# A change to a kernel

A Trainium2 kernel in raw Bass. Each change is traced through the code before it is run; then its result is given, and at the end why.

## The inputs

From the reference program:

~~~python
D_MODEL = 1024
BATCH = 1
SEQ = 512
DEPTH = 1
CHUNK = 64
N_META = 16
Q_BLOCK = 128
HEAD_DIM = 64
H_SB = 8
H_DIFF = 4
D_SB = H_SB * HEAD_DIM
D_DIFF = H_DIFF * 2 * HEAD_DIM
D_MIX = D_SB + D_DIFF
D_IN = 3 * D_SB + 3 * D_DIFF
N_BUCKETS = 32
MAX_DISTANCE = 128
N_EXPERTS = 32
TOP_K = 4
D_FF = D_MODEL
SWIGLU_ALPHA = 1.702
SWIGLU_LIMIT = 7.0
EXPERT_BLOCK = 128
NORM_EPS = 1e-6
SUBLN_EPS = 1e-5
NEG_BIG = -1e30
kernel_name = "hymba_stickbreak_diffattn_gptoss_moe"
_drawn_inputs = setup_inputs
def setup_inputs(seed: int = 0) -> dict:
    key = jax.random.key(seed)
    ks = jax.random.split(key, 20)
    f32 = jnp.float32
    nrm = lambda k, shape, s: jax.random.normal(k, shape, f32) * s
    return {
        "x": nrm(ks[0], (BATCH, SEQ, D_MODEL), 1.0),
        "meta_tokens": nrm(ks[1], (N_META, D_MODEL), 1.0),
        "rel_bias": nrm(ks[2], (N_BUCKETS, H_DIFF), 0.3),
        "attn_norm": 1.0 + nrm(ks[3], (DEPTH, D_MODEL), 0.02),
        "w_in": nrm(ks[4], (DEPTH, D_MODEL, D_IN), D_MODEL ** -0.5),
        "w_out": nrm(ks[5], (DEPTH, D_MIX, D_MODEL), D_MIX ** -0.5),
        "lambda_q1": nrm(ks[6], (DEPTH, HEAD_DIM), 0.1),
        "lambda_k1": nrm(ks[7], (DEPTH, HEAD_DIM), 0.1),
        "lambda_q2": nrm(ks[8], (DEPTH, HEAD_DIM), 0.1),
        "lambda_k2": nrm(ks[9], (DEPTH, HEAD_DIM), 0.1),
        "subln_gain": 1.0 + nrm(ks[10], (DEPTH, 2 * HEAD_DIM), 0.02),
        "ffn_norm": 1.0 + nrm(ks[11], (DEPTH, D_MODEL), 0.02),
        "w_router": nrm(ks[12], (DEPTH, D_MODEL, N_EXPERTS), D_MODEL ** -0.5),
        "b_router": nrm(ks[13], (DEPTH, N_EXPERTS), 0.01),
        "w1": nrm(ks[14], (DEPTH, N_EXPERTS, D_MODEL, 2 * D_FF), D_MODEL ** -0.5),
        "b1": nrm(ks[15], (DEPTH, N_EXPERTS, 2 * D_FF), 0.01),
        "w2": nrm(ks[16], (DEPTH, N_EXPERTS, D_FF, D_MODEL), D_FF ** -0.5),
        "b2": nrm(ks[17], (DEPTH, N_EXPERTS, D_MODEL), 0.01),
        "final_norm": 1.0 + nrm(ks[18], (D_MODEL,), 0.02),
    }
def setup_inputs(seed=0):
    import zlib
    import numpy as np
    out = dict(_drawn_inputs(seed))
    spreads = {}
    factors = {'lambda_k2': 4.229, 'b1': 8.0, 'b2': 8.0, 'final_norm': 2.905}
    for name, (base, spread) in spreads.items():
        noise = np.random.default_rng([zlib.crc32(name.encode()), seed]).standard_normal(out[name].shape)
        drawn = base * np.exp(spread * noise) if base else spread * noise
        out[name] = __import__('jax').numpy.asarray(drawn.astype(out[name].dtype))
    for name, factor in factors.items():
        out[name] = (out[name] * factor).astype(out[name].dtype)
    return out
~~~

## The kernel

This version passes the check below. Parts that the changes do not touch are left out, as marked.

~~~python
import numpy as np
import concourse.bass as bass
from concourse import mybir
from contextlib import ExitStack
F32 = mybir.dt.float32
BF16 = mybir.dt.bfloat16
I32 = mybir.dt.int32
U32 = mybir.dt.uint32
ACT = mybir.ActivationFunctionType
ALU = mybir.AluOpType
AX = mybir.AxisListType
P = 128
D = 1024
KT = D // P
T = 512
TT = T // P
META = 16
NKEY = META + T
HD = 64
HS, HF = 8, 4
NE, TOPK = 32, 4
SLOTS = 32
Q = P // SLOTS
QD = D // Q
# ... lines 25 to 28 left out
CH = 8192
# ... lines 30 to 87 left out
        self.eng, self.sem, self.n = eng, sem, 0
# ... lines 89 to 92 left out
def build(nc, I, out):
    ctx = ExitStack()
    with ctx:
        def sb(name, shape, dt=F32):
            return ctx.enter_context(nc.sbuf_tensor("sb_" + name, shape, dt))
        def sem(name):
            return ctx.enter_context(nc.semaphore(name))
        btab = nc.dram_tensor("btab", [HF, P, NREL], F32, kind="Internal")
        xfd = nc.dram_tensor("xfd", [Q * T + P, QD], F32, kind="Internal").ap()
        acc = nc.dram_tensor("accd", [T + SLOTS, D], F32, kind="Internal").ap()
        def token_tile(table, t):
            return table[Q * P * t:Q * P * (t + 1), :].rearrange("(p c) n -> p (c n)", c=Q)
        arena = sb("arena", [P, 6 * CH])
        def slot(i):
            return arena[:, i * CH:(i + 1) * CH].rearrange("p (h k n) -> p h k n", h=2, k=KT)
        def w1t(par):
            return arena[:, 3 * par * CH:(3 * par + 2) * CH].rearrange("p (k n) -> p k n", k=KT)
        def w2t(par):
            return arena[:, (3 * par + 2) * CH:(3 * par + 3) * CH].rearrange("p (k n) -> p k n", k=KT)
        stick = arena[:, 0:CH]
# ... lines 113 to 118 left out
        dif = arena[:, CH:2 * CH]
        scb = [dif[:, 2 * i * NKEY:2 * (i + 1) * NKEY].rearrange("p (s n) -> p s n", s=2) for i in range(4)]
        ofs = 8 * NKEY
# ... lines 122 to 133 left out
        ofs += 2 * HF * META
        assert ofs <= CH
        fgain = arena[:, 0:D]
# ... lines 137 to 142 stand in the diff
        o += 4 * T
        qd = arena[:, o:o + 4 * T].rearrange("p (f q) -> p f q", f=4)
        o += 4 * T
        zmask = [arena[:, o + i * ZW:o + (i + 1) * ZW] for i in range(2)]
        assert o + 2 * ZW <= 4 * CH
        res = arena[:, 4 * CH - TT * D:4 * CH].rearrange("p (t d) -> p t d", t=TT)
        o = 4 * CH
        h = arena[:, o:o + TT * D].rearrange("p (t d) -> p t d", t=TT)
        kT = arena[:, o:o + KT * NKEY].rearrange("p (f n) -> p f n", f=KT)
        o += KT * NKEY
        nT = arena[:, o:o + KT * NKEY].rearrange("p (k n) -> p k n", k=KT)
        mixT = arena[:, o:o + HF * T].rearrange("p (k n) -> p k n", k=HF)
        cstage = arena[:, o:o + NCB]
        o += KT * NKEY
        vreg = arena[:, o:o + 5 * D]
        v = vreg.rearrange("p (t d) -> p t d", t=5)
        o += 5 * D
        bias = arena[:, o:o + HF * NKEY].rearrange("p (h c) -> p h c", h=HF)
        bchunk = arena[0:NE, o:o + D]
        mid = arena[0:NE, o + D:o + D + D // 2].bitcast(BF16)
        o += HF * NKEY
        left = arena[:, o:6 * CH]
        gain = vreg[:, 0:D]
        stage = [vreg[:, D:2 * D], vreg[:, 2 * D:3 * D]]
        stT = [vreg[:, (3 + i) * D:(4 + i) * D].rearrange("p (k n) -> p k n", k=KT) for i in range(2)]
        mx = vreg[0:META, 3 * D:4 * D]
        wr = left[:, 0:KT * NE].rearrange("p (k e) -> p k e", k=KT)
# ... lines 170 to 173 left out
        e4 = left[:, 332:336]
        oh = left[:, 336:464].rearrange("p (k e) -> p k e", k=TOPK)
        ohg = left[:, 464:592].rearrange("p (k e) -> p k e", k=TOPK)
# ... lines 177 to 182 stand in the diff
        def pairs(rows, j):
            return rows.rearrange("p (n j) -> p j n", j=2)[:, j, :]
        xg = [work[:, 0:QD], work[:, QD:2 * QD]]
        xT = turned(2 * QD)
        gat = [work[:, 3 * QD:4 * QD], work[:, 4 * QD:5 * QD]]
        actT = turned(5 * QD)
        yb = [work[b * SLOTS:(b + 1) * SLOTS, 6 * QD:10 * QD] for b in range(2)]
# ... lines 190 to 215 left out
        cin = hot[:, 64 + P // 2:64 + P // 2 + NG // 2].bitcast(BF16)
        keyd, onesf, junk = (hot[:, 192 + i * NE:192 + (i + 1) * NE] for i in range(3))
        assert o + 2 * NREL <= 5 * 512
# ... lines 219 to 225 stand in the diff
        rk = sb("rk", [P, TT, NE])
        slots = sb("slots", [P, TT, P], BF16)
        selb = sb("selb", [P, 2, SLOTS], BF16)
        egf = sb("egf", [P, NG])
        b64 = sb("b64", [P, NG])
        gates = sb("gates", [P, NG])
        sidx = sb("sidx", [P, NG], I32)
        etab = sb("etab", [1, NG], I32)
        btabi = sb("btabi", [1, NE], I32)
        ptab = sb("ptab", [1, NG - 2], I32)
        order = sb("order", [1, NE], I32)
        gidx = sb("gidx", [P, 2], I32)
        sidc = sb("sidc", [P, 2], I32)
        c6 = sb("c6", [P, 9])
        sm = sb("sm", [P, 50])
        ss, rs, rinv, ntop = sm[:, 0:5], sm[:, 5:13], sm[:, 13:18], sm[:, 18:19]
        gcol, nlam, lsum, tot = sm[:, 22:23], sm[:, 23:24], sm[:, 24:26], sm[:, 26:27]
        nm, nx, ny, eps6, eps5 = sm[:, 29:33], sm[:, 33:34], sm[:, 34:35], sm[:, 35:36], sm[:, 38:39]
        ones1 = sm[:, 39:40]
        nx5, ny5 = sm[:, 40:45], sm[:, 45:50]
        PS = ctx.enter_context(nc.psum_tensor("PS", [P, 8, 512], F32))
        PF = PS[:, :, :].rearrange("p b n -> p (b n)")
        ca_in, cb_in, gain_in, meta_in = sem("ca_in"), sem("cb_in"), sem("gain_in"), sem("meta_in")
        x_in = [sem(f"x_in{t}") for t in range(TT)]
# ... lines 250 to 252 left out
        btab_out, bias_in, bch_in = sem("btab_out"), sem("bias_in"), sem("bch_in")
# ... lines 254 to 273 left out
        lg_done, e4_in, e4_ready, msk_ready = sem("lg_done"), sem("e4_in"), sem("e4_ready"), sem("msk_ready")
        rank_done, nb_ready, bs_done, cmp_ready = sem("rank_done"), sem("nb_ready"), sem("bs_done"), sem("cmp_ready")
        tab_done, tab_ready = sem("tab_done"), sem("tab_ready")
        code_ready, codes_done, place_ready, places_done = (sem("code_ready"), sem("codes_done"), sem("place_ready"),
# ... lines 278 to 283 stand in the diff
                                                         sem("list_step"), sem("list_ready"))
        xg_in = [sem("xg_in0"), sem("xg_in1")]
        xT_done, xT_ready, sel_ready = sem("xT_done"), sem("xT_ready"), sem("sel_ready")
        up_done, y_done = sem("up_done"), sem("y_done")
# ... lines 288 to 290 left out
        acc_in, fin_sq, fin_ready, out_out = sem("acc_in"), sem("fin_sq"), sem("fin_ready"), sem("out_out")
        fin_gain, fin_root, fin_odd = sem("fin_gain"), sem("fin_root"), sem("fin_odd")
# ... lines 293 to 300 left out
        PSTEPS = KT * (len(units) - EARLY)
# ... lines 302 to 311 left out
        def w1v(e, c):
            return I["w1"][e, c * QD:(c + 1) * QD, :].rearrange("(p j) n -> p j n", j=2)
        def w2v(e, c):
            return I["w2"][e, 2 * c * QD:2 * (c + 1) * QD, :].rearrange("(c p j) n -> p c j n", c=2, j=2)
# ... lines 316 to 318 left out
        def _(sp):
            sp.dma_start(mx, I["meta_tokens"]).then_inc(meta_in, 16)
            sp.dma_start(gain, I["attn_norm"].to_broadcast([P, D])).then_inc(gain_in, 16)
            for t in range(TT):
                sp.dma_start(h[:, t, :], I["x"][t * P:(t + 1) * P, :]).then_inc(x_in[t], 16)
            sp.dma_start(gcol, I["subln_gain"].rearrange("a p -> p a")).then_inc(lam_in, 16)
            for j, n in enumerate(("lambda_q1", "lambda_k1", "lambda_q2", "lambda_k2")):
                sp.dma_start(lamv[:, j, :], I[n].to_broadcast([P, HD])).then_inc(lam_in, 16)
            for g in range(6):
                sp.dma_start(slot(g // 2)[:, g % 2], I["w_in"][:, g * 512:(g + 1) * 512]
# ... lines 329 to 333 left out
            sp.dma_start(bias, bass.AP(btab, REL0 - META - (T - P), [[NREL - 1, P], [P * NREL, HF], [1, NKEY]]))\
                .then_inc(bias_in, 16)
            def wo_load(n):
                sp.dma_start(wo[:, n], I["w_out"][:, n * 512:(n + 1) * 512]
# ... lines 338 to 343 left out
            for t in range(TT):
                sp.dma_start(res[:, t, :], I["x"][t * P:(t + 1) * P, :]).then_inc(x_in[t], 16)
# ... lines 346 to 349 left out
            sp.dma_start(wr, I["w_router"].rearrange("(k p) e -> p k e", p=P)).then_inc(rout_in, 16)
            sp.dma_start(br, I["b_router"].to_broadcast([P, NE])).then_inc(rout_in, 16)
            sp.wait_ge(o_done, HF * TT)
            sp.dma_start(gain, I["ffn_norm"].to_broadcast([P, D])).then_inc(gain_in, 16)
# ... lines 354 to 367 left out
            sp.dma_start(acc[T:T + SLOTS, :], res[0:SLOTS, 0, :]).then_inc(h_out, 16)
            sp.dma_start(xfd[Q * T:Q * T + P, :], stage[1][:, 0:QD]).then_inc(xf_out[TT - 1], 16)
            for c in range(2):
                sp.dma_start(w2d(0, c), w2v(0, c)).then_inc(w2_full[0][c], 16)
            sp.wait_ge(h_out, 16 * (TT + 1))
            for t in range(TT):
                sp.wait_ge(xf_out[t], 32 if t == TT - 1 else 16)
            sp.wait_ge(tab_ready, 1)
            sp.wait_ge(xg_in[0], 16)
            w1_load(1, 1)
            w1_load(1, 3)
            for c in range(2):
                sp.dma_start(w2d(1, c), w2v(1, c)).then_inc(w2_full[1][c], 16)
            with sp.Fori(1, NE // 2) as i:
                for par in range(2):
                    e = sp.value_load(order[0:1, bass.ds(2 * i + par, 1)], min_val=0, max_val=NE - 1)
                    last = sp.value_load(btabi[0:1, bass.ds(2 * i + (par - 2), 1)], min_val=1, max_val=MAXBLK)
                    for c in range(4):
                        sp.wait_ge(w1_read, 4 * last + c)
                        sp.dma_start(w1t(par)[:, 2 * c:2 * c + 2, :],
                                     I["w1"][bass.ds(e, 1), c * QD:(c + 1) * QD, :]
                                     .rearrange("e (p j) n -> p (e j) n", j=2)).then_inc(w1_full[par][c], 16)
                    for c in range(2):
                        sp.wait_ge(w2_read if c == 0 else y_done, last)
                        sp.dma_start(w2d(par, c),
                                     I["w2"][bass.ds(e, 1), 2 * c * QD:2 * (c + 1) * QD, :]
# ... lines 394 to 399 stand in the diff
                sp.dma_start(fh[:, t, :], acc[t * P:(t + 1) * P, :]).then_inc(x_in[t], 16)
            for t in range(TT):
                sp.wait_ge(fin_odd if t % 2 else fin_ready, t // 2 + 1)
                sp.dma_start(out[t * P:(t + 1) * P, :], fg[:, t, :]).then_inc(out_out, 16)
            sp.wait_ge(out_out, 16 * TT)
        @block.gpsimd
        def _(pool):
            step = Steps(pool, pool_step)
            pool.dma_start(cstage, I["cb"]).then_inc(cb_in, 16)
            zero = Steps(pool, zeros_ready)
            zero(nc.gpsimd.memset(arena[:, 3 * CH + 8 * T:3 * CH + 8 * T + 2 * ZW], 0.0))
            pool.wait_ge(consts_ready, 2)
            for half, tiles in enumerate(HALVES):
                for s in range(2):
                    for end in (WID[tiles[0]], HW):
# ... lines 415 to 423 stand in the diff
                step(nc.gpsimd.tensor_tensor(bchunk, bchunk, low[:, cols], ALU.subtract))
                step(nc.gpsimd.tensor_copy(mid, bchunk))
                step(nc.gpsimd.tensor_copy(ball[NE:2 * NE, cols], mid))
                step(nc.gpsimd.tensor_tensor(bchunk, bchunk, mid, ALU.subtract))
                step(nc.gpsimd.tensor_copy(ball[2 * NE:3 * NE, cols], bchunk))
            nc.gpsimd.memset(ones1, 1.0).then_inc(ball_ready, 1)
            pool.wait_ge(ball_ready, 1)
            pool.wait_ge(bias_in, 16)
            nc.gpsimd.memset(bias[0:HD, :, NKEY - HD:NKEY], -NEG).then_inc(masked, 1)
# ... lines 433 to 438 left out
            def gather(n, b):
# ... lines 440 to 442 left out
                nc.gpsimd.tensor_tensor(sm[:, 36:37], ones1, ones1, ALU.mult).then_inc(gather_turn, 1)
                pool.indirect_dma_start(out=xg[b], out_offset=None, in_=xfd, in_offset=bass.IndirectOffsetOnAxis(
                    ap=gidx[:, b:b + 1], axis=0)).then_inc(xg_in[b], 16)
            def scatter(n, b):
                pool.wait_ge(scatter_turn, n + 1)
                pool.wait_ge(y_ready, 5 * n + 5)
                nc.gpsimd.tensor_tensor(sm[:, 37:38], ones1, ones1, ALU.mult).then_inc(scatter_turn, 1)
                pool.indirect_dma_start(out=acc, out_offset=bass.IndirectOffsetOnAxis(
                    ap=sidc[0:SLOTS, b:b + 1], axis=0), in_=yb[b], in_offset=None,
                    compute_op=ALU.add).then_inc(y_out, 16)
# ... lines 453 to 462 left out
            nc.gpsimd.tensor_tensor(sm[:, 37:38], ones1, ones1, ALU.mult).then_inc(scatter_turn, 1)
            nc.gpsimd.tensor_tensor(sm[:, 21:22], ones1, ones1, ALU.mult).then_inc(added, 2)
            scatter(0, 0)
            with pool.Fori(0, MAXBLK // 2) as i:
                for b in range(2):
                    g = 2 * i + (1 + b)
                    with pool.If(g < nb):
# ... lines 470 to 473 left out
                        nc.gpsimd.tensor_tensor(sm[:, 21:22], ones1, ones1, ALU.mult).then_inc(added, 1)
# ... lines 475 to 480 left out
        def _(act):
# ... lines 482 to 487 left out
            act.dma_start(ca[:, :], I["ca"]).then_inc(ca_in, 16)
            act.dma_start(ct, I["ct"]).then_inc(ca_in, 16)
            act.dma_start(hot, I["hot"]).then_inc(hot_in, 16)
            act.dma_start(rs[0:NE, 0:HF], I["rel_bias"]).then_inc(hot_in, 16)
            srcs = [mx] + [h[:, t, :] for t in range(TT)]
            def nT_copy(i):
# ... lines 494 to 497 left out
                act.activation(nT[:, :, c0:c0 + rows].rearrange("p (b k) n -> p b k n", b=2),
                               PS[:, s:s + 2, :].rearrange("p b (k n) -> p b k n", k=4)[:, :, :, 0:rows],
                               ACT.Copy).then_inc(nT_ready, 1)
            act.wait_ge(eps_ready, 3)
            for i in range(5):
                rows = META if i == 0 else P
                act.wait_ge(meta_in if i == 0 else x_in[i - 1], 16)
                if i == 4:
                    act.wait_ge(ss_done, 1)
                act.activation(PS[0:rows, 2 * (i % 4):2 * (i % 4) + 2, :],
                               srcs[i].rearrange("p (b n) -> p b n", b=2), ACT.Square,
                               accum_out=ss[0:rows, i:i + 1]).then_inc(ss_done, 1)
# ... lines 510 to 513 left out
            def query_copies(u0, u1):
                for u in range(u0, u1):
# ... lines 516 to 519 left out
                    if g == 0:
                        act.activation(qs[:, f, :], PS[:, banks[u][0], :], ACT.Copy).then_inc(q_ready, 1)
# ... lines 522 to 547 left out
            for r in range(ROUNDS):
# ... lines 549 to 554 left out
                act.activation(wTx[:, 0:4, :], turned(5 * r), ACT.Copy).then_inc(wa_ready, 1)
# ... lines 556 to 560 left out
                act.activation(wTx[:, 4:6, :], turned(5 * r + 1)[:, 0:2, :], ACT.Copy).then_inc(wa_ready, 1)
# ... lines 562 to 567 left out
                act.activation(wTm[0:META, :, :], turned(5 * r + 3)[0:META, :, :], ACT.Copy).then_inc(wa_ready, 1)
                act.wait_ge(pv_done, r + 1)
                low, high = sorted(HALVES[r % 2])
                act.activation(qs[:, r // 2, :].rearrange("p (t q) -> p t q", q=P)[:, low:high + 1:high - low, :],
                               turned(5 * r + 4)[:, 0:2, :], ACT.Copy).then_inc(stick_ready, 1)
            query_copies(done, len(units))
            def diff_exp(i):
                w = META + P * (i % TT + 1)
                act.wait_ge(sc_ready, 2 * i + 2)
                for s in range(2):
                    sc = scb[i % 4][:, s, 0:w]
                    act.activation(sc, sc, ACT.Exp, scale=-1.0, bias=nmd[:, i % 4, s:s + 1],
                                   accum_out=rsd[:, i % 4, s:s + 1]).then_inc(p_ready, 1)
            def diff_copies(i):
                t = i % TT
                act.wait_ge(aT_done, i + 1)
                act.activation(aTb[i % 2][:, 0:t + 1, :],
                               PS[:, 4, 0:(t + 1) * P].rearrange("p (b q) -> p b q", q=P),
                               ACT.Copy).then_inc(aTx_ready, 1)
            def diff_squares(i):
# ... lines 588 to 590 left out
                act.activation(osq, oall[:, i, :], ACT.Square,
                               accum_out=ssd[:, i:i + 1]).then_inc(osq_done, 1)
            act.wait_ge(lo_done, 2)
            act.activation(losc, PS[:, 5, 0:2 * HF * META], ACT.Copy).then_inc(lo_ready, 1)
# ... lines 595 to 603 left out
            def token_norm(t):
# ... lines 605 to 608 left out
                act.activation(stage[t % 2], res[:, t, :], ACT.Square, accum_out=ss[:, t:t + 1])\
                    .then_inc(hsq_done, 1)
                act.wait_ge(hsq_done, t + 1)
                rsqrt(ss[:, t:t + 1], rinv[:, t:t + 1], D, eps6)
            for t in range(TT):
# ... lines 614 to 618 left out
                act.activation(stT[t % 2].rearrange("p (b k) n -> p b k n", b=2),
                               PS[:, 4:6, :].rearrange("p b (k n) -> p b k n", k=4),
                               ACT.Copy).then_inc(xfT_ready, 1)
# ... lines 622 to 624 left out
                act.activation(e4, v8[:, 0:TOPK], ACT.Exp, bias=ntop[:, 0:1], accum_out=tot)\
                    .then_inc(e4_ready, 1)
            def xT_copy(n, b):
                act.wait_ge(xT_done, n + 1)
                act.activation(xT, PS[:, 7, 0:QD].rearrange("p (j n) -> p j n", j=2), ACT.Copy)\
                    .then_inc(xT_ready, 1)
            def sigmoid(n, b):
                act.wait_ge(gat_ready, n + 1)
# ... lines 633 to 638 stand in the diff
            with act.Fori(0, (MAXBLK + 1) // 2) as i:
                for b in range(2):
                    g = 2 * i + b
                    with act.If(g < nb):
                        act.preload_act_table(ACT.Sigmoid)
                        act.wait_ge(actT_done, g + 1)
                        act.activation(actT, PS[:, 6, 0:QD].rearrange("p (j n) -> p j n", j=2), ACT.Copy)\
                            .then_inc(actT_ready, 1)
                        with act.If(g + 1 < nb):
                            sigmoid(g + 1, 1 - b)
                        act.nop()
# ... lines 650 to 659 stand in the diff
                act.wait_ge(fin_root, u // 2 + 1)
                act.activation(fg[:, u + 1, :], fg[:, u + 1, :], ACT.Copy, scale=rinv[:, u + 1:u + 2])\
                    .then_inc(fin_odd, 1)
        @block.vector
        def _(dve):
# ... lines 665 to 667 left out
            nc.vector.memset(ss, 1.0).then_inc(eps_ready, 1)
            nc.vector.memset(tot, 1.0).then_inc(w1_read, 3)
            def rsqrt(src, y, n, eps, ready, count):
                rows = slice(0, src.shape[0])
                dve.wait_ge(ready, count)
                step(nc.vector.tensor_scalar(nx[rows], src, 1.0 / n, eps, ALU.mult, ALU.add))
                step(nc.vector.tensor_scalar(ny[rows], y, y, nx[rows], ALU.mult, ALU.mult))
                step(nc.vector.tensor_scalar(ny[rows], ny[rows], -0.5, 1.5, ALU.mult, ALU.add))
                step(nc.vector.tensor_tensor(y, y, ny[rows], ALU.mult))
            def rsqrt_units(src, y, nx, ny, n, eps, ready, count):
                dve.wait_ge(ready, count)
                step(nc.vector.tensor_scalar(nx, src, 1.0 / n, eps, ALU.mult, ALU.add))
                step(nc.vector.tensor_tensor(ny, y, y, ALU.mult))
                step(nc.vector.tensor_tensor(ny, ny, nx, ALU.mult))
                step(nc.vector.tensor_scalar(ny, ny, -0.5, 1.5, ALU.mult, ALU.add))
# ... lines 683 to 686 left out
            nc.vector.tensor_copy(identb, ident).then_inc(consts_ready, 1)
            dve.wait_ge(consts_ready, 2)
            srcs = [mx] + [h[:, t, :] for t in range(TT)]
            rsqrt_units(ss, rinv, nx5, ny5, D, 1e-6, rinv_ready, 1)
# ... lines 691 to 703 left out
            for j in range(2):
                step(nc.vector.tensor_tensor(lamv[:, 2 * j, :], lamv[:, 2 * j, :], lamv[:, 2 * j + 1, :], ALU.mult))
                step(nc.vector.reduce_sum(lsum[:, j:j + 1], lamv[:, 2 * j, :], AX.X))
            nc.vector.tensor_scalar(gcol, gcol, 1.0 - LAMBDA_INIT, None, ALU.mult).then_inc(lam_exp, 1)
            def kept_copies(u0, u1):
                for u in range(u0, u1):
# ... lines 710 to 714 left out
                    if g in (1, 4):
                        ft = f + (0 if g == 1 else 4)
                        nc.vector.tensor_copy(kT[:, ft, :].rearrange("p (b n) -> p b n", b=2),
                                              PS[:, b:b + 2, 0:NKEY // 2]).then_inc(kv_ready, 1)
# ... lines 719 to 761 left out
            def scores(i):
# ... lines 763 to 772 left out
                if lo:
                    if hh == 0:
                        dve.wait_ge(lo_ready, 1)
                    for s in range(2):
                        nc.vector.tensor_tensor_reduce(
                            scb[c][:, s, 0:lo], losc[:, (s * HF + hh) * META:(s * HF + hh + 1) * META], bt[:, 0:lo],
                            1.0, FAR,
                            ALU.add, ALU.min, nmd[:, c, 2 + s:3 + s]).then_inc(dve_step, 1)
                        step.n += 1
                    dve.wait_ge(dve_step, step.n)
                for s in range(2):
                    nc.vector.tensor_tensor_reduce(
                        scb[c][:, s, lo:w], PS[:, n + s, 0:w - lo], bt[:, lo:w], 1.0,
                        nmd[:, c, 2 + s:3 + s] if lo else FAR,
                        ALU.add, ALU.min, nmd[:, c, s:s + 1]).then_inc(sc_ready, 1)
# ... lines 788 to 807 left out
            def half_rows(m):
                t, n = m % TT, m // TT
                dve.wait_ge(half_done, m + 1)
                dve.wait_ge(x_in[t], 32)
                part = res[:, t, n * 512:(n + 1) * 512]
                nc.vector.tensor_tensor(part, PS[:, 5, :], part, ALU.add).then_inc(half_kept, 1)
# ... lines 814 to 839 left out
            def token_rows(t):
                for n in range(2):
                    dve.wait_ge(op_done, 2 * t + n + 1)
                    nc.vector.tensor_tensor(res[:, t, n * 512:(n + 1) * 512], PS[:, (2 * t + n) % 4, :],
                                            res[:, t, n * 512:(n + 1) * 512], ALU.add).then_inc(h_ready, 1)
                rsqrt(ss[:, t:t + 1], rinv[:, t:t + 1], D, 1e-6, rinv_ready, 2 + t + 1)
# ... lines 846 to 850 left out
            for t in range(TT):
# ... lines 852 to 856 left out
                step(nc.vector.tensor_tensor(lg, PS[:, 6, 0:NE], br, ALU.add))
# ... lines 858 to 862 left out
                step(nc.vector.tensor_tensor(oh, i8f.unsqueeze(2).to_broadcast([P, TOPK, NE]), ie, ALU.is_equal))
                step(nc.vector.tensor_reduce(gr, oh.rearrange("p k e -> p e k"), AX.X, ALU.add))
                nc.vector.tensor_copy(msk[:, t, :], gr).then_inc(msk_ready, 1)
                dve.wait_ge(e4_ready, t + 1)
# ... lines 867 to 875 stand in the diff
                step(nc.vector.tensor_copy(
                    g6[:, t, :, 3:6],
                    cb[:, B_TOK + 3 * t:B_TOK + 3 * t + 3].unsqueeze(1).to_broadcast([P, NE, 3])))
            step(nc.vector.memset(onesf, 1.0))
            dve.wait_ge(rank_done, 2)
            for t in range(TT):
                step(nc.vector.scalar_tensor_tensor(rk[:, t, :], PS[:, 6, 64 + t * NE:64 + (t + 1) * NE], 1.0,
                                                    msk[:, t, :], ALU.add, ALU.mult))
            step(nc.vector.tensor_scalar(rk[:, :, :], rk[:, :, :], -1.0, None, ALU.add))
            step(nc.vector.tensor_copy(nbt[:, 0:1], PS[0:NE, 7, 0:1]))
            step(nc.vector.tensor_scalar(nbt[:, 1:1 + THR], ct[0:NE, T_THR:T_THR + THR], nbt[:, 0:1], None, ALU.is_lt))
            step(nc.vector.reduce_sum(nblk, nbt[:, 1:1 + THR], AX.X))
            step(nc.vector.tensor_scalar(nblk, nblk, 1.0, None, ALU.add))
            step(nc.vector.tensor_scalar(nbrep, cb[0:NE, B_ONE:B_ONE + P], nblk, None, ALU.mult))
            ie0 = ct[0:NE, T_IE:T_IE + NE]
            step(nc.vector.tensor_scalar(code, nblk, ca[0:NE, C_CM:C_CM + 1], ca[0:NE, C_CA:C_CA + 1],
                                         ALU.mult, ALU.add))
            nc.vector.tensor_scalar(keyd, ident[0:NE, 0:NE], code, None, ALU.mult).then_inc(code_ready, 1)
# ... lines 894 to 898 left out
            step(nc.vector.scalar_tensor_tensor(junk, PS[0:NE, 7, 0:NE], code, onesf, ALU.is_lt, ALU.mult,
                                                accum_out=rank))
            step(nc.vector.scalar_tensor_tensor(junk, ie0, rank, ct[0:NE, T_PL:T_PL + NE], ALU.is_equal, ALU.mult,
                                                accum_out=place))
            nc.vector.tensor_scalar(keyd, ident[0:NE, 0:NE], place, None, ALU.mult).then_inc(place_ready, 1)
# ... lines 904 to 909 left out
            step(nc.vector.tensor_tensor(ends[:, 1:2], ends[:, 0:1], nblk, ALU.subtract))
            step(nc.vector.tensor_scalar(cmp, ct[0:NE, T_IG:T_IG + NG], ends[:, 0:1], None, ALU.is_ge))
            step(nc.vector.tensor_scalar(cin, ct[0:NE, T_IG:T_IG + NG], ends[:, 1:2], None, ALU.is_ge))
            nc.vector.tensor_tensor(cin, cin, cmp, ALU.subtract).then_inc(cmp_ready, 1)
# ... lines 914 to 916 left out
            step(nc.vector.scalar_tensor_tensor(ptab[:, :], prow[:, 2:NG], float(AHEAD), prow[:, 0:NG - 2],
                                                ALU.mult, ALU.add))
            step(nc.vector.tensor_copy(order[:, :], PS[0:1, 4, NE:2 * NE]))
            step(nc.vector.tensor_tensor(b64[:, :], ct[:, T_IG:T_IG + NG], PS[:, 5, 128:128 + NG], ALU.subtract))
# ... lines 921 to 923 left out
            nc.vector.memset(nx, 0.0).then_inc(tab_ready, 1)
# ... lines 925 to 939 left out
            def slot_rows(n, b, r):
# ... lines 941 to 947 left out
                nc.vector.tensor_scalar(c6[:, 7:8], c6[:, 5:6], ca[:, C_D:C_D + 1], ca[:, C_B:C_B + 1],
                                        ALU.mult, ALU.add).then_inc(list_step, 1)
                nc.vector.tensor_scalar(c6[:, 8:9], c6[:, 5:6], ca[:, C_R:C_R + 1], ca[:, C_R:C_R + 1],
                                        ALU.mult, ALU.subtract).then_inc(list_step, 1)
                nc.vector.tensor_scalar(gates[:, bass.ds(n, 1)], c6[:, 0:1], c6[:, 1:2], c6[:, 2:3],
                                        ALU.add, ALU.add).then_inc(list_step, 1)
                dve.wait_ge(list_step, 5 * n + 5)
                nc.vector.tensor_scalar(gidx[:, b:b + 1], c6[:, 6:7], float(Q), c6[:, 7:8], ALU.mult, ALU.add)\
                    .then_inc(list_ready, 1)
                nc.vector.tensor_tensor(sidx[:, bass.ds(n, 1)], c6[:, 6:7], c6[:, 8:9], ALU.subtract)\
                    .then_inc(idx_kept, 1)
            def hidden(n, b):
                gate, lin = PS[:, b, 0:QD], PS[:, b, QD:2 * QD]
# ... lines 961 to 964 left out
                nc.vector.tensor_tensor(gat[b], gat[b], PS[:, 2 + b, 0:QD], ALU.mult).then_inc(hid_step, 1)
                dve.wait_ge(hid_step, 2 * n + 2)
                nc.vector.scalar_tensor_tensor(gat[b], lin, 1.0, gat[b], ALU.add, ALU.mult).then_inc(act_ready, 1)
            def outputs(n, b):
                dve.wait_ge(y_done, n + 1)
                dve.wait_ge(added, n + 1)
                for c in range(Q):
                    rows = slice(c * SLOTS, (c + 1) * SLOTS)
                    nc.vector.tensor_scalar(yb[b][:, c * QD:(c + 1) * QD], PS[rows, 4, 0:QD],
# ... lines 974 to 989 left out
            with dve.Fori(0, (MAXBLK + 1) // 2) as i:
                for b in range(2):
                    g = 2 * i + b
                    with dve.If(g < nb):
                        with dve.If(g + 1 < nb):
                            hidden(g + 1, 1 - b)
                        dve.nop()
                        slot_rows(g + 4, b, i + 2)
                        slot_list(g + 5)
# ... lines 999 to 1009 stand in the diff
                dve.wait_ge(fin_gain, u + 2)
                nc.vector.tensor_scalar(nx5[:, 4:5], rinv[:, u:u + 1], 1.0, None, ALU.mult).then_inc(fin_root, 1)
                nc.vector.tensor_scalar(fg[:, u, :], fg[:, u, :], rinv[:, u:u + 1], None, ALU.mult)\
                    .then_inc(fin_ready, 1)
        @block.tensor
        def _(pe):
            mm = nc.tensor.matmul
            pe.wait_ge(consts_ready, 2)
            for i in range(5):
# ... lines 1019 to 1022 left out
                for k in range(KT):
                    last = nc.tensor.transpose(PS[:, 2 * (i % 4) + k // 4, (k % 4) * P:(k % 4) * P + rows],
                                               stage[i % 2][0:rows, k * P:(k + 1) * P], ident[0:rows, 0:rows])
# ... lines 1026 to 1028 left out
            for b in range(2):
                mm(PS[0:HF, b, 0:328], rs[0:NE, 0:HF], hot[:, b * 328:(b + 1) * 328],
                   start=True, stop=True).then_inc(brow_mm, 1)
            pe.wait_ge(brow_ready, 2)
            def project(k0, k1):
                for i in range(k0, k1):
                    u, k = i // KT, i % KT
# ... lines 1036 to 1047 left out
                    io = dict(start=k == 0, stop=k == KT - 1)
                    if g in (0, 3):
                        last = mm(PS[:, b, :], w[:, k, f * P:(f + 1) * P], nT[:, k, META:NKEY], **io)
                    elif g in (1, 4):
                        n = NKEY // 2
                        mm(PS[:, b, 0:n], w[:, k, f * P:(f + 1) * P], nT[:, k, 0:n], **io)
                        last = mm(PS[:, b + 1, 0:n], w[:, k, f * P:(f + 1) * P], nT[:, k, n:NKEY], **io)
                    elif f < 4:
                        last = mm(PS[:, b, :], nT[:, k, META + f * P:META + (f + 1) * P], w[:, k, :], **io)
# ... lines 1057 to 1287 left out
            mm(PS[0:NE, 7, 0:NE], onesf, keyd, start=True, stop=True).then_inc(codes_done, 1)
            pe.wait_ge(place_ready, 1)
            mm(PS[0:NE, 7, 0:NE], onesf, keyd, start=True, stop=True).then_inc(places_done, 1)
            pe.wait_ge(nb_ready, 1)
            mm(PS[0:NE, 7, 0:2], later, nb2, start=True, stop=True).then_inc(bs_done, 1)
            pe.wait_ge(cmp_ready, 1)
            mm(PS[:, 5, 0:NG], onesb[0:NE, :], cmp, start=True, stop=True)
            mm(PS[:, 5, 128:128 + NG], nbrep, cmp, start=True, stop=True)
            mm(PS[:, 5, 256:256 + NG], erep, cin, start=True, stop=True)
            mm(PS[0:1, 4, 0:NE], ee[:, 1:2], at, start=True, stop=True)
            mm(PS[0:1, 4, NE:2 * NE], ee[:, 0:1], at, start=True, stop=True).then_inc(tab_done, 1)
            def turn_x(n, b, r):
# ... lines 1300 to 1302 left out
                for j in range(2):
                    last = nc.tensor.transpose(PS[:, 7, j * P:(j + 1) * P], pairs(xg[b], j), ident)
                last.then_inc(xT_done, 1)
            def slot_product(n):
                pe.wait_ge(slots_ready, n * 5 + 5)
                for t in range(TT):
                    last = mm(PS[:, 5, 0:6], slots[:, t, :], g6c[:, t, :], start=t == 0, stop=t == TT - 1)
# ... lines 1310 to 1314 left out
            def group(c):
                return slice(c * SLOTS, (c + 1) * SLOTS)
            def up(g, at_place, par, b):
                w = w1t(par).rearrange("p k (a c n) -> p k a c n", a=2, c=Q)
                for k in range(KT):
                    if k % 2 == 0:
                        pe.wait_ge(w1_full[par][k // 2], (at_place // 2) * 16 + 16)
                    for c in range(Q):
                        last = mm(PS[group(c), b, :].rearrange("p (a n) -> p a n", a=2),
                                  xT[:, k % 2, group(k // 2)], w[:, k, :, c, :], start=k == 0, stop=False)
# ... lines 1325 to 1327 left out
                bias1 = ball[:, 0:2 * D].rearrange("p (a c n) -> p a c n", a=2, c=Q)
                for c in range(Q):
                    last = mm(PS[group(c), b, :].rearrange("p (a n) -> p a n", a=2), selb[:, b, :],
# ... lines 1331 to 1339 left out
            def down(g, at_place, par):
                w = w2t(par)
                for k in range(KT):
                    if k % 4 == 0:
# ... lines 1344 to 1350 stand in the diff
            def finish_block(g, at_place, par, b, i):
                pe.wait_ge(act_ready, g + 1)
                for j in range(2):
                    last = nc.tensor.transpose(PS[:, 6, j * P:(j + 1) * P], pairs(gat[b], j), ident)
                last.then_inc(actT_done, 1)
# ... lines 1356 to 1371 stand in the diff
            up(0, 0, 0, 0)
            turn_x(1, 1, 0)
            slot_product(3)
            up_of(1, places_of(1)[0], 1)
            with pe.Fori(0, (MAXBLK + 1) // 2) as i:
                for b in range(2):
                    g = 2 * i + b
                    with pe.If(g < nb):
# ... lines 1380 to 1382 left out
                        with pe.Else():
                            finish_block(g, here, 1, b, i)
                        pe.nop()
                        with pe.If(g + 2 < nb):
# ... lines 1387 to 1392 stand in the diff
    a, ct, b, hot = shape_constants()
    arrays = {}
    for name, value in inputs.items():
        value = np.ascontiguousarray(value)
        if name in ("x", "w_in", "w_out", "w_router", "w1", "b1", "w2", "b2"):
# ... lines 1398 to 1404 left out
    out = nc.dram_tensor("out", (T, D), F32, kind="ExternalOutput").ap()
    build(nc, aps, out)
    r = run_bass_kernel_spmd(nc, [arrays], core_ids=[0])
    return r.results[0]["out"].reshape(1, T, D)
~~~

## The check

Each version is built for the chip and then run in the instruction-level simulator with its race detector on. The run must end, and the outputs must be finite and agree with the reference within bounds. A version can fail by a data race, a semaphore race, a deadlock, NaN or inf, wrong values, a read of memory that it has not written, or a refusal by the build. The simulator fills memory that was never written with NaN and refuses most reads of bytes that still belong to an earlier tile. The race detector takes semaphore waits and drains, with what follows from them, as order. Queue order serves between TensorE's matmuls and transposes, except in the row-tile case below; on another engine it does not order a compute instruction's write after an earlier compute instruction's read, whatever the distance. It also counts as data races, when nothing orders them, two engines on one PSUM bank and 32-partition quadrant, reads included; two matmuls from different row tiles of one tiling mode into one bank and quadrant; and two Pool instructions in which different Q7 cores both read or both write the same 16 partitions, the cores being counted from each operand's start partition. A wait on an engine's compute instruction covers its earlier compute instructions. Most reads of SBUF or PSUM bytes last written under another tensor's name are refused, padding included.

## Change 1, to the kernel above

~~~diff
--- before.py
+++ after.py
@@ -137,6 +137,7 @@
         fh = arena[:, D:5 * D].rearrange("p (t d) -> p t d", t=TT)
         fsq = arena[:, 5 * D:9 * D].rearrange("p (t d) -> p t d", t=TT)
         fg = arena[:, 9 * D:13 * D].rearrange("p (t d) -> p t d", t=TT)
+        fb2 = arena[0:NE, 13 * D:14 * D]
         wo = slot(2)
         o = 3 * CH
         qs = arena[:, o:o + 4 * T].rearrange("p (f q) -> p f q", f=4)
@@ -177,6 +178,7 @@
         gd = left[:, 592:624]
         gr = left[:, 624:656]
         rt = left[:, 656:664]
+        gk = arena[:, o - HF * NKEY:o - HF * NKEY + P].rearrange("p (t e) -> p t e", t=TT)
         work = sb("work", [P, 5 * 512])
         def turned(o):
             return work[:, o:o + QD].rearrange("p (j n) -> p j n", j=2)
@@ -219,7 +221,8 @@
         later1, strib, onesb = cb[:, B_MASK:B_MASK + P], cb[:, B_TRI:B_TRI + P], cb[:, B_ONE:B_ONE + P]
         ca = sb("ca", [P, NCA])
         ident = ca[:, C_ID:C_ID + P]
-        ball = sb("ball", [P, 3 * D], BF16)
+        ball = sb("ball", [P, 2 * D], BF16)
+        gT = sb("gT", [NE, T])
         g6 = sb("g6", [P, TT, NE, 6], BF16)
         osq = sb("osq", [P, P])[:, :]
         g6c = sb("g6c", [P, TT, 6], BF16)
@@ -278,6 +281,8 @@
                                                           sem("places_done"))
         gather_turn, scatter_turn, idx_kept = sem("gather_turn"), sem("scatter_turn"), sem("idx_kept")
         added = sem("added")
+        gk_ready, gT_done, gT_ready = sem("gk_ready"), sem("gT_done"), sem("gT_ready")
+        b2_in, rows_over, copies_over, sum_done = sem("b2_in"), sem("rows_over"), sem("copies_over"), sem("sum_done")
         w1_full = [[sem(f"w1_full{par}{c}") for c in range(4)] for par in range(2)]
         w2_full = [[sem(f"w2_full{par}{c}") for c in range(2)] for par in range(2)]
         slots_ready, list_done, list_step, list_ready = (sem("slots_ready"), sem("list_done"),
@@ -394,6 +399,7 @@
                                      .rearrange("e (c p j) n -> p (e c) j n", c=2, j=2)).then_inc(w2_full[par][c], 16)
             nb = sp.value_load(btabi[0:1, NE - 1:NE], min_val=1, max_val=MAXBLK)
             sp.wait_ge(up_done, nb)
+            sp.dma_start(fb2, I["b2"]).then_inc(b2_in, 16)
             sp.dma_start(fgain, I["final_norm"].to_broadcast([P, D])).then_inc(acc_in, 16)
             sp.wait_ge(y_out, nb * 16)
             for t in range(TT):
@@ -415,9 +421,8 @@
                         zero(nc.gpsimd.tensor_copy(zmask[half][:, s * HW + end - P:s * HW + end], later1))
             step(nc.gpsimd.memset(ball[:, :], 0.0))
             low = ball[0:NE, :]
-            for c in range(3):
-                src = I["b1"][:, c * D:(c + 1) * D] if c < 2 else I["b2"]
-                pool.dma_start(bchunk, src).then_inc(bch_in, 16)
+            for c in range(2):
+                pool.dma_start(bchunk, I["b1"][:, c * D:(c + 1) * D]).then_inc(bch_in, 16)
                 pool.wait_ge(bch_in, 16 * (c + 1))
                 cols = slice(c * D, (c + 1) * D)
                 step(nc.gpsimd.tensor_copy(low[:, cols], bchunk))
@@ -633,6 +638,8 @@
                 act.activation(PS[:, 2 + b, 0:QD], gat[b], ACT.Sigmoid, scale=HID_ALPHA).then_inc(sig_ready, 1)
             act.wait_ge(tab_ready, 1)
             nb = act.value_load(btabi[0:1, NE - 1:NE], min_val=1, max_val=MAXBLK)
+            act.wait_ge(gT_done, 1)
+            act.activation(gT[:, :], PS[0:NE, 0, :], ACT.Copy).then_inc(gT_ready, 1)
             xT_copy(0, 0)
             sigmoid(0, 0)
             xT_copy(1, 1)
@@ -650,10 +657,12 @@
                         xT_copy(g + 2, b)
                     act.nop()
             act.preload_act_table_set("natural_log_exp_and_others")
+            act.activation(sm[:, 20:21], ones1, ACT.Copy).then_inc(copies_over, 1)
             for u in (0, 2):
                 for t in (u, u + 1):
-                    act.wait_ge(x_in[t], 48)
-                    act.activation(fsq[:, t, :], fh[:, t, :], ACT.Square, accum_out=ss[:, t:t + 1]).then_inc(fin_sq, 1)
+                    act.wait_ge(sum_done, t + 1)
+                    act.activation(fsq[:, t, :].rearrange("p (b n) -> p b n", b=2), PS[:, 2 * t:2 * t + 2, :],
+                                   ACT.Square, accum_out=ss[:, t:t + 1]).then_inc(fin_sq, 1)
                 act.wait_ge(fin_sq, u + 2)
                 rsqrt(ss[:, u:u + 2], rinv[:, u:u + 2], D, eps6)
             for u in (0, 2):
@@ -867,9 +876,11 @@
                 step(nc.vector.reciprocal(rt[:, 0:1], tot))
                 step(nc.vector.tensor_scalar(e4, e4, rt[:, 0:1], None, ALU.mult))
                 step(nc.vector.tensor_tensor(ohg, e4.unsqueeze(2).to_broadcast([P, TOPK, NE]), oh, ALU.mult))
-                step(nc.vector.tensor_reduce(gd, ohg.rearrange("p k e -> p e k"), AX.X, ALU.add))
-                step(nc.vector.tensor_copy(g6[:, t, :, 0], gd))
-                step(nc.vector.tensor_tensor(gd, gd, g6[:, t, :, 0], ALU.subtract))
+                nc.vector.tensor_reduce(gk[:, t, :], ohg.rearrange("p k e -> p e k"), AX.X, ALU.add)\
+                    .then_inc(gk_ready, 1)
+                dve.wait_ge(gk_ready, t + 1)
+                step(nc.vector.tensor_copy(g6[:, t, :, 0], gk[:, t, :]))
+                step(nc.vector.tensor_tensor(gd, gk[:, t, :], g6[:, t, :, 0], ALU.subtract))
                 step(nc.vector.tensor_copy(g6[:, t, :, 1], gd))
                 step(nc.vector.tensor_tensor(gd, gd, g6[:, t, :, 1], ALU.subtract))
                 step(nc.vector.tensor_copy(g6[:, t, :, 2], gd))
@@ -999,11 +1010,12 @@
                         outputs(g, b)
                         selector(g + 2, b)
                     dve.nop()
+            nc.vector.memset(nx, 0.0).then_inc(rows_over, 1)
             dve.wait_ge(acc_in, 16)
-            for u in (0, 2):
-                for t in (u, u + 1):
-                    dve.wait_ge(x_in[t], 48)
-                    nc.vector.tensor_tensor(fg[:, t, :], fh[:, t, :], fgain, ALU.mult).then_inc(fin_gain, 1)
+            for t in range(TT):
+                dve.wait_ge(fin_sq, t + 1)
+                nc.vector.tensor_tensor(fg[:, t, :].rearrange("p (b n) -> p b n", b=2), PS[:, 2 * t:2 * t + 2, :],
+                                        fgain.rearrange("p (b n) -> p b n", b=2), ALU.mult).then_inc(fin_gain, 1)
             for u in (0, 2):
                 rsqrt_units(ss[:, u:u + 2], rinv[:, u:u + 2], nx5[:, u:u + 2], ny5[:, u:u + 2], D, 1e-6,
                             rinv_ready, 2 + TT + 1 + u // 2)
@@ -1344,7 +1356,7 @@
                         pe.wait_ge(w2_full[par][k // 4], (at_place // 2) * 16 + 16)
                     for n in range(Q):
                         last = mm(PS[group(n), 4, 0:QD], actT[:, k % 2, group(k // 2)],
-                                  w[:, k, n * QD:(n + 1) * QD], start=False, stop=k == KT - 1)
+                                  w[:, k, n * QD:(n + 1) * QD], start=k == 0, stop=k == KT - 1)
                     if k == 3:
                         last.then_inc(w2_read, 1)
                 last.then_inc(y_done, 1)
@@ -1356,16 +1368,18 @@
                 turn_x(g + 2, b, i + 1)
                 slot_product(g + 4)
                 pe.wait_ge(sel_ready, g + 2)
-                for n in range(Q):
-                    mm(PS[group(n), 4, 0:QD], selb[:, b, :], ball[:, 2 * D + n * QD:2 * D + (n + 1) * QD],
-                       start=True, stop=False)
                 pe.wait_ge(actT_ready, g + 1)
                 down(g, at_place, par)
             pe.wait_ge(tab_ready, 1)
             nb = pe.value_load(btabi[0:1, NE - 1:NE], min_val=1, max_val=MAXBLK)
             slot_product(0)
+            pe.wait_ge(gk_ready, TT)
+            for t in range(TT):
+                last = nc.tensor.transpose(PS[0:NE, 0, t * P:(t + 1) * P], gk[:, t, :], ident)
+            last.then_inc(gT_done, 1)
             turn_x(0, 0, 0)
             slot_product(1)
+            pe.wait_ge(gT_ready, 1)
             pe.wait_ge(list_ready, 2)
             slot_product(2)
             pe.wait_ge(xT_ready, 1)
@@ -1387,6 +1401,20 @@
                             up_of(g + 2, following, b)
                         pe.nop()
                     pe.nop()
+            pe.wait_ge(b2_in, 16)
+            for t in range(TT):
+                if t == 2:
+                    pe.wait_ge(rows_over, 1)
+                    pe.wait_ge(copies_over, 1)
+                for n in range(2):
+                    mm(PS[:, 2 * t + n, :], gT[:, t * P:(t + 1) * P], fb2[:, n * 512:(n + 1) * 512],
+                       start=True, stop=False, skip_group_check=True)
+            for t in range(TT):
+                pe.wait_ge(x_in[t], 48)
+                for n in range(2):
+                    last = mm(PS[:, 2 * t + n, :], ident, fh[:, t, n * 512:(n + 1) * 512],
+                              start=False, stop=True, skip_group_check=True)
+                last.then_inc(sum_done, 1)
 def kernel(**inputs):
     import concourse.bacc as bacc
     from concourse.bass_utils import run_bass_kernel_spmd
~~~

### Trace

1. The hunks in order.
 - `fb2 = arena[0:NE, 13 * D:14 * D]` is a new view.
 - `gk` is a new 128-column view at the start of the old `bias` region.
 - `ball` shrinks to `2 * D`, and `gT` [32, 512] is a new tensor.
 - New semaphores are gk_ready, gT_done, gT_ready, b2_in, rows_over, copies_over and sum_done.
 - SP loads `b2` into fb2 after `up_done`. Pool builds only b1 chunks.
 - ACT copies bank 0 to gT, later signals copies_over, and squares from PSUM.
 - DVE keeps the gates in gk, signals rows_over, and multiplies PSUM by fgain.
 - PE's `down` starts its own group and the b2 matmuls in `finish_block` go. Four gk transposes go to bank 0, and a final gT×b2 plus identity×fh sum goes to banks 0 to 7.

2. Addresses. CH = 8192, so arena has 49152 columns. From `o = 4 * CH` = 32768, kT adds 8 × 528 = 4224 (36992), nT adds 4224 (41216), vreg adds 5120 (46336), and bias adds 2112 (48448). `left` is 48448 to 49152. gk is therefore 46336 to 46464. fb2 is 13312 to 14336, just after fg (9216 to 13312) and inside w1t(0) (0 to 16384).

3. fb2. Does the load overwrite live weights? `sp.wait_ge(up_done, nb)` stands before `sp.dma_start(fb2, I["b2"])`, and the last read of w1t(0) is an `up`. The views fgain, fh, fsq, fg and fb2 are disjoint. PE waits `b2_in` 16 before reading. No conflict here.

4. ball. Chunks c = 0, 1 fill columns 0 to 2048 and bias1 reads `ball[:, 0:2 * D]`. The removed third chunk had only the removed matmuls as printed readers. bch_in reaches 16 and 32, matching the waits. SBUF falls by 2048 bytes per partition and rises by 2048 for gT, so the space is unchanged.

5. gk, writer side. DVE writes `gk[:, t, :]` with `gk_ready` reaching 1 to 4, then waits `t + 1` before reading it back. Earlier users of the bytes (bchunk on Pool, bias on DVE) belong to phases finished before routing. PE waits `gk_ready` TT = 4, so read-after-write holds.

6. gk, who writes next? w2t(1) is `arena[:, 5 * CH:6 * CH]`, columns 40960 to 49152, as k = 8 rows of 1024. Its second half, k = 4 to 7, is 45056 to 49152. gk lies inside it. SP fills it with `sp.dma_start(w2d(1, c), w2v(1, c))`, after `sp.wait_ge(tab_ready, 1)` and `sp.wait_ge(xg_in[0], 16)`. The question is whether either wait covers the PE transposes of gk.

7. tab_ready comes from DVE's `memset(nx, 0.0)` after the tables. PE itself waits `tab_ready` 1 before `slot_product(0)`, and the transposes come after that. This wait is earlier than the reads, so it cannot cover them. It does cover the older users of `left`, which finish before the tables.

8. xg_in[0] reaches 16 when the first gather lands. That gather needs gidx from `slot_rows(0)`, which needs the result of `slot_product(0)`. PE's order is `slot_product(0)`, `pe.wait_ge(gk_ready, TT)`, four transposes, `turn_x(0, 0, 0)`. The product precedes the transposes, so a signal on it covers only earlier PE work. The gather's effect on PE comes at `turn_x`, after the transposes, which is the wrong direction for ordering SP behind them.

9. Could another link exist? gT_done goes to ACT only; gT_ready goes back to PE only. No changed line gives SP, Pool, or DVE's first `slot_rows` a wait on either. ACT's `xT_copy(0, 0)` follows the gT copy, but its xT_ready is not among SP's waits before w2d(1). Lines 440 to 442 in `gather`, 941 to 947 in `slot_rows` and the body of `w1_load` are left out; the diff changes none of them, and none can name the new semaphores.

10. Could those unseen lines use an older semaphore that PE raises after the transposes? The next PE signals are xT_done 1 (which needs gather 0) and the `slot_product(1)` signal (after `turn_x(0)`). Waiting for these before gather 0 would be a circle. Between xg_in[0] and w2d(1) stand only `w1_load(1, 1)` and `w1_load(1, 3)`, whose destinations in w1t(1) do not touch gk. The DMA write of gk's bytes is therefore not ordered after the transposes on the printed lines. By time the DMA likely lands later, since a gather takes microseconds, but the detector accounts for order and not for timing.

11. Bank 0 for gT. The transposes write `PS[0:NE, 0, :]`. The earlier DVE reads of bank 0 in `token_rows` precede the last routing reduction on DVE, which raises gk_ready to 4. ACT reads after gT_done 1, and PE waits gT_ready 1 before `up(0, 0, 0, 0)`, so bank 0 is free again.

12. `down`. With `start=k == 0`, each of four 32-partition groups clears its own quadrant of bank 4 at k = 0 only, where k = 1 to 7 accumulate. `sel_ready` and `actT_ready` waits remain before it. On trn2 the Trainium skill's PSUM page gives the clear as bank × written quadrants, so the four groups do not disturb each other.

13. Final sums. Banks 0 to 3 are written first: the last hidden's reads precede act_ready nb, waited in `finish_block`. Banks 4 and 5 were read by DVE, 6 and 7 by ACT; rows_over and copies_over follow the loops on those engines and are waited at t = 2. Every bank gets one start and one stop. fh is waited with `x_in[t]` 48.

14. Tail readers. ACT waits sum_done t + 1; DVE waits fin_sq t + 1, so the two reads of a bank pair are ordered. fgain has acc_in 16. DVE takes one PSUM operand and one SBUF operand. The gate-weighted b2 sum equals the bias that each block used to add, so the values agree.

15. Waiting cycles: gT_done needs only slot_product(0) and gk; b2_in needs up_done nb. Neither depends on a later consumer, so no circle appears.

16. Ranking: the one fault found is gk's reuse under w2t(1). The PE read after `slot_product(0)` and SP's w2d(1, 1) write share columns 46336 to 46464 with no order between them. That is met early, before the block loop. The forecast is a data race.

Verdict before the run: it fails with a data race (chance of passing: 17 in 100).

### Result

The version failed with a data race.

~~~text
RaceCondition: Single-core race (core 0)
WRITE(sb_arena) without proper synchronization with prior op READ(sb_arena) which is PE instruction #957, but this WRITE is only synchronized with PE instructions through #956. The current op is SDMA packets on HWDGE queue of SP (qSPDynamicHW) engines 0,1,2,3,4,5,6,7,8,9,10,11,12,13,14,15 (#49 on engine 0).
Prior Instruction I-3525 :  PE Matmult wait:S[gk_ready]>=4 out=[dt.float32@PS_set:[[4096, 32], [1, 128]]] in=[dt.float32@sb_ca_set:[[166, 128], [1, 128]], dt.float32@sb_arena_set+46336:[[49152, 128], [1, 32]]] start_tensor_calc=True stop_tensor_calc=True is_transpose=True tile_size=(128, 32) tile_position=(0, 0) 
Current Instruction I-126 :  SP DMACopy out=[dt.float32@sb_arena_set+45056:[[49152, 128], [2048, 2], [1, 2048]]] in=[dt.float32@in_w2_set+1572864:[[2048, 128], [262144, 2], [1, 2048]]] queue=qSPDynamicHW mode=Copy oob_is_err=True cce_op=AluOpType.bypass single_packet=False ant_dge_precooked=True  update:S[w2_full11]+=16
~~~

## Trying a fix

Steps 6 to 8 found this fault: PE #957 reading 46336 is the first `gk` transpose; the SP write from 45056 is `w2d(1, 1)`, ordered only through PE #956. SP needs a wait on `gT_done`, whose last transpose covers all four.

~~~diff
--- before.py
+++ after.py
@@ -382,4 +382,5 @@
             w1_load(1, 1)
             w1_load(1, 3)
+            sp.wait_ge(gT_done, 1)
             for c in range(2):
                 sp.dma_start(w2d(1, c), w2v(1, c)).then_inc(w2_full[1][c], 16)
~~~

`gT_done` rises once, on the last of four transposes, so the wait orders every PE read of `gk` before the load; `tab_ready` covers DVE's reads. PE reaches that signal needing only `slot_product(0)` and `gk_ready`, so no circle forms. Later loads into these bytes follow behind. No space is added. The remaining risk is a second fault at the final sums in banks 0 to 7, which this early race could have hidden. Chance of passing: 80 in 100.

The patched version passed the check.

The run confirms that the added wait cures the race and that no other fault stops the check; the patched version was not run on a chip. The `w2d(1, 0)` load, which ends at column 45056 and so misses `gk`, now waits too.

## Why change 1 failed

The deciding rule is the check's: only waits and drains, with what follows from them, order one engine against another. The Trainium skill's architecture overview likewise says that engines synchronize only through semaphores and that unsynced access to the same memory is a real hazard.

Before the change the gates stood in `gd`, also under `w2t(1)`, but on the printed lines only DVE used it, ahead of its `tab_ready` signal.

A chip could put `w2` values into `gT`, the transposed gates that weight `b2`. How often that happens was not tried.

The trace in hindsight. Steps 6 to 10 decided it; the message confirms the columns, the load and the missing order.

Steps 8 to 10 leaned on left-out bodies of `gather`, `slot_rows` and `w1_load`; the message settles that nothing there orders this pair. The remark in step 10 that the DMA "likely lands later" is a guess, not run.

To carry over. When a new view reuses bytes of a buffer that a later DMA refills, find the waits ahead of that DMA and check that, with what follows from them, they cover the last use of the view on every engine that touches it. A wait on the same engine's earlier instruction does not cover reads inserted after it.
